# A change to a kernel

A Trainium2 kernel in Tile for eight cores. Each change is traced through the code before it is run; then its result is given, and at the end why.

## The inputs

From the reference program:

~~~python
D_MODEL = 1024
BATCH = 1
SEQ = 512
DEPTH = 1
GRID_W = 64
CTX_LEN = 256
EPS = 1e-6
MLA_HEADS = 8
MLA_NOPE = 64
MLA_ROPE = 32
MLA_V_HEAD = 64
MLA_Q_LORA = 384
MLA_KV_LORA = 256
MLA_WIDTH = MLA_HEADS * MLA_V_HEAD
MLA_SCALE = (MLA_NOPE + MLA_ROPE) ** -0.5
ROPE_AXIS_DIM = MLA_ROPE // 2
ROPE_THETA = 10000.0
Q_BLOCK = 128
GLA_HEADS = 4
GLA_HEAD_K = 128
GLA_HEAD_V = 128
GLA_KEY = GLA_HEADS * GLA_HEAD_K
GLA_VALUE = GLA_HEADS * GLA_HEAD_V
GLA_QSCALE = GLA_HEAD_K ** -0.5
GATE_RANK = 16
GATE_NORM = 16.0
GLA_CHUNK = 64
D_FF = 2816
CONV_W = 3
IN_SPLITS = (MLA_Q_LORA, MLA_KV_LORA, MLA_ROPE, GLA_KEY, GLA_KEY, GLA_VALUE, GLA_VALUE, 2 * GATE_RANK, 2 * D_MODEL)
IN_COLS = sum(IN_SPLITS)
kernel_name = "hybrid_mla_gla_convglu_dit"
~~~

The reference program's inputs, by name, type and shape, before any split over the cores:

~~~text
x: bfloat16 [1, 512, 1024]
c: bfloat16 [1, 1024]
ctx: bfloat16 [1, 256, 1024]
c_ctx: bfloat16 [1024]
w_ada: bfloat16 [1, 1024, 6144]
b_ada: bfloat16 [1, 6144]
norm1_g: bfloat16 [1, 1024]
w_in: bfloat16 [1, 1024, 4800]
q_norm_g: bfloat16 [1, 384]
w_uq: bfloat16 [1, 384, 768]
kv_norm_g: bfloat16 [1, 256]
w_ukv: bfloat16 [1, 256, 1024]
gla_w_decay: bfloat16 [1, 2, 16, 512]
gla_b_decay: bfloat16 [1, 2, 512]
gla_norm_g: bfloat16 [1, 128]
w_br_mla: bfloat16 [1, 512, 1024]
w_br_gla: bfloat16 [1, 512, 1024]
w_out: bfloat16 [1, 1024, 1024]
norm2_g: bfloat16 [1, 1024]
w_up: bfloat16 [1, 1024, 5632]
conv_w: bfloat16 [1, 3, 3, 2816]
conv_b: bfloat16 [1, 2816]
w_down: bfloat16 [1, 2816, 1024]
final_g: bfloat16 [1024]
~~~

## The kernel

This version passes the check below. Parts that the changes do not touch are left out, as marked.

~~~python
import numpy as np
import ml_dtypes
from concourse import mybir
import concourse.bass as bass
BF = mybir.dt.bfloat16
F32 = mybir.dt.float32
FR = mybir.dt.float32r
ACT = mybir.ActivationFunctionType
ALU = mybir.AluOpType
AX = mybir.AxisListType
# ... lines 11 to 17 stand in the diff
    return {}
def _bf(a):
    return np.asarray(a, dtype=np.float32).astype(ml_dtypes.bfloat16)
def _consts():
    ident = np.eye(128, dtype=np.float32)
    blk = np.kron(np.eye(2), np.ones((64, 64)))
    per_dir = []
    s = np.arange(128)
    for d in range(2):
# ... lines 27 to 33 stand in the diff
        par = np.zeros((128, 2))
        par[:, d] = 1
        per_dir.append(np.concatenate([L / 16, U / 16, L, swap, tot / 16, par], axis=1))
    cdir = _bf(np.stack(per_dir))
    t = np.arange(512)
    row, col = (t // 64).astype(np.float64), (t % 64).astype(np.float64)
    inv = 10000.0 ** (-np.arange(0, 16, 2) / 16.0)
    ar, ac = row[:, None] * inv, col[:, None] * inv
    ang = np.concatenate([ar, ar, ac, ac], axis=1)
    tq = np.concatenate([np.cos(ang).T, np.sin(ang).T], axis=0)
    tk = np.zeros((8, 64, 96))
    for r in range(8):
        tk[r, :, :64] = tq[:, 64 * r:64 * r + 64]
        tk[r, :32, 64:] = 1.0
    return _bf(ident), cdir, tq.astype(np.float32), tk.astype(np.float32)
def kernel(tc, ins, outs):
    nc = tc.nc
    out = outs[0]
    V, S, P, T, SY = nc.vector, nc.scalar, nc.gpsimd, nc.tensor, nc.sync
    ident_np, cdir_np, tq_np, tk_np = _consts()
    ident_d = nc.inline_tensor(ident_np, name="c_ident")
    cdir_d = nc.inline_tensor(cdir_np, name="c_dir")
    tq_d = nc.inline_tensor(tq_np, name="c_tq")
    tk_d = nc.inline_tensor(tk_np, name="c_tk")
    ET = mybir.EngineType
    regs = [ET.SP, ET.Activation, ET.DVE]
    pid = nc.partition_id(engines=regs)
    dr = nc.snap(pid % 2, engines=regs)
    gh = nc.snap(pid // 2, engines=[ET.SP, ET.Activation])
    x, ctx = ins["x"][0], ins["ctx"][0]
    w_in, w_ada = ins["w_in"][0], ins["w_ada"][0]
    from contextlib import ExitStack
    with ExitStack() as es:
        sb = es.enter_context(tc.sbuf_pool(name="sb", bufs=1))
        wk = es.enter_context(tc.sbuf_pool(name="wk", bufs=2))
        ps = es.enter_context(tc.psum_pool(name="ps", bufs=1))
        def mm(name, shape=(128, 512), dt=F32):
            return ps.tile(list(shape), dt, name=name, tag="mm", bufs=4)
        def acc(name, shape=(128, 512), dt=F32):
            return ps.tile(list(shape), dt, name=name, tag="acc", bufs=2)
        def wide(name, shape=(128, 1024), dt=F32):
            return ps.tile(list(shape), dt, name=name, tag="wide", bufs=1)
        early = tc.sbuf_pool(name="early", bufs=1)
        pools = {"cur": early.__enter__()}
        def T_(shape, name, dt=BF):
            keep = name in PERSIST or pools["cur"] is None
            return (sb if keep else pools["cur"]).tile(list(shape), dt, name=name, tag=ALIAS.get(name, name))
        SYNC = mybir.DependencyInfo(mybir.DependencyClass.Sync, mybir.DependencyReason.DATA)
        def after(inst, name):
            tc.add_manual_dep(inst.ins, name, SYNC, reason="queue order")
        chain = []
        def ld(dst, src, depth=0, eng=None):
            i = (eng or SY).dma_start(out=dst, in_=src)
            if depth and len(chain) >= depth:
                after(i, chain[-depth].ins.name)
            chain.append(i)
# ... lines 90 to 109 stand in the diff
        vof = {}
        for nm, n in vec_src:
            a = ins[nm]
            a = a if len(a.shape) == 1 else a[0]
# ... lines 114 to 166 stand in the diff
        for t, nm, nk in ((wbg, "w_br_gla", 4), (wbm, "w_br_mla", 4), (wo, "w_out", 8)):
# ... lines 168 to 175 stand in the diff
        epst = sb.tile([128, 1], F32, name="epst")
        V.memset(epst[:], EPS)
        def rsqrt(dst, src, n=128):
# ... lines 179 to 189 stand in the diff
                for k in range(8):
                    T.matmul(pm[:, b, :], w[:, k, b * 128:(b + 1) * 128], sc[:, :, k], start=(k == 0), stop=False)
                T.matmul(pm[:, b, :], brow[:, boff + b * 128:boff + (b + 1) * 128], ones[0:1, 0:2], start=False, stop=True)
            return pm
        def bcast(dst, src, pattern, kind):
            with tc.collective(replica_groups=G8, shared_outs=[dst], sems=1) as cc:
                (rs,) = cc.sems
                inc = cc.remote_dma_broadcast_einops(dst, src, remote_sem=rs, **{kind: pattern})
                cc.wait_inc(rs, inc, acquire=[dst])
        pm1 = mod_part("a", wa1, 2, 0)
        ms1 = T_([128, 4], "ms1", F32)
# ... lines 201 to 206 stand in the diff
        V.tensor_copy(vec[:], pv[:])
# ... lines 208 to 425 stand in the diff
        u1 = T_([128, 512], "u1", F32)
        u2 = T_([128, 512], "u2", F32)
# ... lines 428 to 445 stand in the diff
        for j in range(6):
            pst = mm(f"pst{j}")
            T.matmul(pst[:], ka[:, j * 128:(j + 1) * 128], qa[:], start=True, stop=True)
            S.activation(pt_[:, j, :], pst[:], ACT.Exp, scale=float(96 ** -0.5))
            T.matmul(poo[:], vp[:, j, :], pt_[:, j, :], start=(j == 0), stop=(j == 5))
            T.matmul(psm[:], ones[:], pt_[:, j, :], start=(j == 0), stop=(j == 5))
        rc = T_([128, 512], "rc", F32)
        S.activation(rc[:], psm[:], ACT.Ln)
        S.activation(rc[:], rc[:], ACT.Exp, scale=-1.0)
        mls = T_([128, 8, 64], "mls")
# ... lines 456 to 474 stand in the diff
        for m in range(3):
            n = msz[m]
            pcw = mm(f"pcw{m}", (128, 10), BF)
            T.transpose(pcw[0:n, :], cw[:, m * 128:m * 128 + n], ident[0:10, 0:10])
            V.tensor_copy(cwT[0:n, m, :], pcw[0:n, :])
            for t in range(9):
                P.tensor_scalar(dg[0:n, m, t, :], ident[0:n, :], cwT[0:n, m, t:t + 1], None, ALU.mult)
        gp = T_([128, 3, 10, 66], "gp")
        P.memset(gp[:], 0.0)
        pm2 = mod_part("b", wa2, 4, 256)
        ms2 = T_([128, 4], "ms2", F32)
        V.tensor_copy(ms2[:], pm2[:, :, 0])
        mod2 = T_([128, 8, 4], "mod2", F32)
        bcast(mod2[:], ms2[:], "R p f -> S p R f", "repeat")
        m2 = mod2[:].rearrange("p r b -> p (r b)")
        gt1, sh2, sc2, gt2 = (m2[:, i * 8:(i + 1) * 8] for i in range(4))
        g2 = T_([128, 8], "g2", F32)
# ... lines 492 to 528 stand in the diff
        sqo = T_([128, 256], "sqo")
        S.activation(sqo[:], og[:], ACT.Square, scale=128 ** -0.5)
        pso = mm("pso", (128, 256))
# ... lines 532 to 538 stand in the diff
        for b in range(8):
            for k in range(4):
                T.matmul(pbg[:, b * 64:(b + 1) * 64], wbg[:, k, b * 128:(b + 1) * 128], yg[:, k * 64:(k + 1) * 64], start=(k == 0), stop=(k == 3))
        om = T_([128, 256], "om")
        mrv = mlr[:].rearrange("p (h d) f -> p h d f", d=2)
        V.tensor_tensor(om[:].rearrange("p (h f) -> p h f", h=4), mrv[:, :, 0, :], mrv[:, :, 1, :], ALU.add)
        pbm = mm("pbm")
        for b in range(8):
            for k in range(4):
                T.matmul(pbm[:, b * 64:(b + 1) * 64], wbm[:, k, b * 128:(b + 1) * 128], om[:, k * 64:(k + 1) * 64], start=(k == 0), stop=(k == 3))
# ... lines 549 to 563 stand in the diff
        def rms(xin, name):
            s_ = T_([128, 512], f"s_{name}")
            S.activation(s_[:], xin[:], ACT.Square, scale=1.0 / 32.0)
            p_ = mm(f"p_{name}", (128, 64))
            for b in range(8):
                T.matmul(p_[:], ones[:], s_[:, b * 64:(b + 1) * 64], start=(b == 0), stop=(b == 7))
            r_ = T_([128, 64], f"r_{name}", F32)
            rsqrt(r_[:], p_[:])
            return r_[:].unsqueeze(1).to_broadcast([128, 8, 64])
        r2 = rms(x1, "n2")
        h2f = T_([128, 512], "h2f", F32)
        h2 = T_([128, 512], "h2")
        V.tensor_tensor(v3(h2f), v3(x1), r2, ALU.mult)
        V.tensor_tensor(v3(h2f), v3(h2f), bc(g2[:]), ALU.mult)
        V.tensor_tensor(v3(h2), v3(h2f), bc(sh2), ALU.add)
        h2g = T_([128, 8, 8, 64], "h2g")
        bcast(h2g[:].rearrange("p r b f -> p r (b f)"), h2[:], "R p f -> S p R f", "repeat")
        gl = T_([128, 3, 512], "gl")
        ac = T_([128, 3, 512], "ac")
        for m in range(3):
            n = msz[m]
            pgt = mm(f"pgt{m}")
            for k in range(8):
                T.matmul(pgt[0:n, :], wug[:, k, m * 128:m * 128 + n], h2g[:, :, k, :], start=(k == 0), stop=(k == 7))
            S.copy(gp[0:n, m, 1:9, 1:65], pgt[0:n, :].rearrange("p (r f) -> p r f", f=64))
        for m in range(3):
            n = msz[m]
            pvl = mm(f"pvl{m}")
            for k in range(8):
                T.matmul(pvl[0:n, :], wuv[:, k, m * 128:m * 128 + n], h2g[:, :, k, :], start=(k == 0), stop=(k == 7))
            pcv = acc(f"pcv{m}")
# ... lines 595 to 597 left out
            S.activation(gl[0:n, m, :], pcv[0:n, :], ACT.Gelu, bias=cwT[0:n, m, 9:10])
            V.tensor_tensor(ac[0:n, m, :], pvl[0:n, :], gl[0:n, m, :], ALU.mult)
        pf = acc("pf")
        for h in range(2):
            dn = T_([128, 8, 4, 64], f"dn{h}")
            drr = T_([128, 8, 256], f"drr{h}")
            for bb in range(4):
                b = 4 * h + bb
                pdn = mm(f"pdn{b}")
                for m in range(3):
                    n = msz[m]
                    T.matmul(pdn[:], wd[0:n, m, b * 128:(b + 1) * 128], ac[0:n, m, :], start=(m == 0), stop=(m == 2))
                eng = S.copy if b % 2 else V.tensor_copy
                eng(dn[:, :, bb, :], pdn[:].rearrange("p (s f) -> p s f", f=64))
            bcast(drr[:], dn[:].rearrange("p s b f -> p s (b f)"), "R p S f -> S p R f", "rearrange")
            for r in range(8):
                T.matmul(pf[:, h * 256:(h + 1) * 256], ident[:], drr[:, r, :], start=(r == 0), stop=(r == 7))
        x2 = T_([128, 512], "x2", F32)
        V.tensor_tensor(v3(x2), v3(pf), bc(gt2), ALU.mult)
        V.tensor_tensor(x2[:], x2[:], x1[:], ALU.add)
        r3 = rms(x2, "n3")
        y = T_([128, 512], "y")
        V.tensor_tensor(v3(x2), v3(x2), r3, ALU.mult)
        V.tensor_tensor(v3(y), v3(x2), bc(vcol("final_g")), ALU.mult)
        pfo = mm("pfo", (64, 1024), BF)
        for b in range(8):
            T.transpose(pfo[:, b * 128:(b + 1) * 128], y[:, b * 64:(b + 1) * 64], ident[:])
        os_ = T_([64, 1024], "os_")
        V.tensor_copy(os_[:, 0:512], pfo[:, 0:512])
        S.copy(os_[:, 512:1024], pfo[:, 512:1024])
        oall = T_([64, 8, 1024], "oall")
        bcast(oall[:], os_[:], "R p f -> S p R f", "repeat")
        for q in range(4):
            (SY if q % 2 else S).dma_start(out=out[0, q * 128:(q + 1) * 128, :].rearrange("(r p) f -> p r f", p=64), in_=oall[:, 2 * q:2 * q + 2, :])
~~~

## The check

Each version is built for the chip and then run in the instruction-level simulator with its race detector on. The run must end, and the outputs must be finite and agree with the reference within bounds. A version can fail by a data race, a semaphore race, a deadlock, NaN or inf, wrong values, a read of memory that it has not written, or a refusal by the build. The simulator fills memory that was never written with NaN and refuses most reads of bytes that still belong to an earlier tile. Tile gives a tile its slot at its first write; tiles of one tag take their slots in the order in which the code first writes them, while other ready work may be reordered; a deadlock over slots is found when the kernel is built.

## Change 1, to the kernel above

~~~diff
--- before.py
+++ after.py
@@ -11,7 +11,7 @@
 G8 = [list(range(8))]
 EPS = 1e-6
 PERSIST = set(
-    "ident cdir vrow xo wgr wgt wbm wbg wo cw cwT ones sc brow wa2 vec hown gr_ mlr".split()
+    "ident vrow xo wbm wbg wo cw cwT ones sc brow wa2 vec gr_ mlr gtr wug wuv wd xT".split()
 )
 ALIAS = {"u1": "eb", "u2": "en"}
 def input_shard_spec():
@@ -27,7 +27,7 @@
         lower = (s[:, None] <= s[None, :]) if d == 0 else (s[:, None] >= s[None, :])
         L = lower * blk
         U = blk - L
-        swap = ident if d == 0 else np.roll(ident, 64, axis=1)
+        swap = ident
         tot = np.zeros((128, 2))
         tot[:64, 0] = 1
         tot[64:, 1] = 1
@@ -90,20 +90,18 @@
             return i
         wada_v = w_ada.rearrange("(p k) c -> p k c", k=8)
         win_v = w_in.rearrange("(k p) c -> p k c", p=128)
-        wlr = T_([128, 8, 768], "wlr")
-        xall = T_([128, 6, 1024], "xall")
-        wa1 = T_([128, 8, 256], "wa1")
         cvec = T_([128, 2, 8], "cvec")
         ld(cvec[:, 0, :], ins["c"][0].rearrange("(p k) -> p k", k=8))
         ld(cvec[:, 1, :], ins["c_ctx"].rearrange("(p k) -> p k", k=8))
+        wa1 = T_([128, 8, 256], "wa1")
+        brow = T_([1, 768], "brow")
         ld(wa1[:], wada_v[:, :, bass.ds(pid * 256, 256)], eng=S)
-        brow = T_([1, 768], "brow")
         ld(brow[:, 0:256], ins["b_ada"][:, bass.ds(pid * 256, 256)], eng=S)
+        xo = T_([96, 1024], "xo")
+        ld(xo[0:64, :], x[bass.ds(pid * 64, 64), :])
+        ld(xo[64:96, :], ctx[bass.ds(pid * 32, 32), :])
         ident = T_([128, 128], "ident")
-        ld(ident[:], ident_d[:, :])
-        xo = T_([96, 1024], "xo")
-        ld(xo[0:64, :], x[bass.ds(pid * 64, 64), :], eng=S)
-        ld(xo[64:96, :], ctx[bass.ds(pid * 32, 32), :], eng=S)
+        ld(ident[:], ident_d[:, :], eng=S)
         vrow = T_([30, 128], "vrow")
         vec_src = [("norm1_g", 8), ("q_norm_g", 3), ("kv_norm_g", 2), ("norm2_g", 8), ("final_g", 8), ("gla_norm_g", 1)]
         o = 0
@@ -114,53 +112,49 @@
             ld(vrow[o:o + n, :], a.rearrange("(k p) -> k p", p=128))
             vof[nm] = (o, n)
             o += n
+        wlr = T_([128, 8, 768], "wlr")
+        xall = T_([128, 6, 1024], "xall")
+        xt = [xall[:, j, :] for j in range(6)]
+        DEP = 2
+        del chain[:]
         ld(wlr[:, :, 384:640], win_v[:, :, 384:640])
         ld(wlr[:, :, 704:736], win_v[:, :, 640:672])
+        ld(wlr[:, :, 0:384], win_v[:, :, 0:384], DEP)
+        tk = T_([128, 96], "tk", F32)
+        ld(tk[64:128, :], tk_d[bass.ds(pid, 1), :, :].rearrange("a p c -> (a p) c"), DEP)
+        ld(xall[:, 4:6, :], ctx.rearrange("(j p) f -> p j f", p=128), DEP)
+        ld(xall[:, 0:2, :], x[0:256, :].rearrange("(j p) f -> p j f", p=128), DEP)
+        ld(xall[:, 2:4, :], x[256:512, :].rearrange("(j p) f -> p j f", p=128), DEP)
+        wkv = T_([128, 8, 256], "wkv")
+        wgl = T_([128, 8, 16], "wgl")
+        wq = T_([128, 8, 128], "wq")
+        ld(wgl[:], win_v[:, :, bass.ds(dr * 16 + 2720, 16)], DEP)
+        ld(wkv[:, :, 0:128], win_v[:, :, bass.ds(gh * 128 + 1184, 128)], DEP)
+        ld(wq[:], win_v[:, :, bass.ds(gh * 128 + 672, 128)], DEP)
+        wdec = T_([17, 128], "wdec")
+        ld(wdec[0:16, :], ins["gla_w_decay"][0][bass.ds(dr, 1), :, bass.ds(gh * 128, 128)].rearrange("a r c -> (a r) c"), DEP)
+        ld(wdec[16:17, :], ins["gla_b_decay"][0][bass.ds(dr, 1), bass.ds(gh * 128, 128)], DEP)
         cdir = T_([128, 516], "cdir")
-        ld(cdir[:], cdir_d[bass.ds(dr, 1), :, :].rearrange("a p c -> p (a c)"))
-        Lc, Uc, Mk, Sw = (cdir[:, i * 128:(i + 1) * 128] for i in range(4))
+        ld(cdir[:], cdir_d[bass.ds(dr, 1), :, :].rearrange("a p c -> p (a c)"), DEP)
+        Lc, Uc, Mk = (cdir[:, i * 128:(i + 1) * 128] for i in range(3))
         tot, par = cdir[:, 512:514], cdir[:, 514:516]
-        tk = T_([128, 96], "tk", F32)
-        ld(tk[64:128, :], tk_d[bass.ds(pid, 1), :, :].rearrange("a p c -> (a p) c"))
-        ld(wlr[:, :, 0:384], win_v[:, :, 0:384])
-        xt = [xall[:, j, :] for j in range(6)]
-        for j in (4, 5, 0, 1, 2, 3):
-            n = 4 if j < 4 else 2
-            jj = j if j < 4 else j - 4
-            src = x if j < 4 else ctx
-            ld(xt[j], src[bass.ds(dr * ((n - 1 - 2 * jj) * 128) + jj * 128, 128), :])
-        wkv = T_([128, 8, 272], "wkv")
-        wq = T_([128, 8, 128], "wq")
-        ld(wkv[:, :, 0:128], win_v[:, :, bass.ds(gh * 128 + 1184, 128)])
-        ld(wkv[:, :, 128:256], win_v[:, :, bass.ds(gh * 128 + 1696, 128)])
-        ld(wkv[:, :, 256:272], win_v[:, :, bass.ds(dr * 16 + 2720, 16)])
-        wdec = T_([17, 128], "wdec")
-        ld(wdec[0:16, :], ins["gla_w_decay"][0][bass.ds(dr, 1), :, bass.ds(gh * 128, 128)].rearrange("a r c -> (a r) c"))
-        ld(wdec[16:17, :], ins["gla_b_decay"][0][bass.ds(dr, 1), bass.ds(gh * 128, 128)])
-        ld(wq[:], win_v[:, :, bass.ds(gh * 128 + 672, 128)])
+        ld(wkv[:, :, 128:256], win_v[:, :, bass.ds(gh * 128 + 1696, 128)], DEP)
         wuq = T_([128, 3, 128], "wuq")
-        ld(wuq[:, :, 0:96], ins["w_uq"][0].rearrange("(k p) c -> p k c", p=128)[:, :, bass.ds(pid * 96, 96)])
+        ld(wuq[:, :, 0:96], ins["w_uq"][0].rearrange("(k p) c -> p k c", p=128)[:, :, bass.ds(pid * 96, 96)], DEP)
         wuk = T_([128, 2, 128], "wuk")
-        ld(wuk[:], ins["w_ukv"][0].rearrange("(k p) c -> p k c", p=128)[:, :, bass.ds(pid * 128, 128)])
+        ld(wuk[:], ins["w_ukv"][0].rearrange("(k p) c -> p k c", p=128)[:, :, bass.ds(pid * 128, 128)], DEP)
         tq = T_([128, 512], "tq", F32)
-        ld(tq[64:128, :], tq_d[:, :])
+        ld(tq[64:128, :], tq_d[:, :], DEP)
+        wgt = T_([128, 3, 8, 128], "wgt")
+        for g, c0 in enumerate((pid * 128 + 2752, pid * 128 + 3776, gh * 128 + 2208)):
+            ld(wgt[:, g, :, :], win_v[:, :, bass.ds(c0, 128)], DEP)
         cw = T_([10, 352], "cw")
-        ld(cw[0:9, :], ins["conv_w"][0].rearrange("a b c -> (a b) c")[:, bass.ds(pid * 352, 352)])
-        ld(cw[9:10, :], ins["conv_b"][:, bass.ds(pid * 352, 352)])
-        DEP = 3
-        ld(brow[:, 256:768], ins["b_ada"][:, bass.ds(pid * 512 + 2048, 512)])
+        ld(cw[0:9, :], ins["conv_w"][0].rearrange("a b c -> (a b) c")[:, bass.ds(pid * 352, 352)], DEP)
+        ld(cw[9:10, :], ins["conv_b"][:, bass.ds(pid * 352, 352)], DEP)
+        ld(brow[:, 256:768], ins["b_ada"][:, bass.ds(pid * 512 + 2048, 512)], DEP)
         wa2 = T_([128, 8, 512], "wa2")
         for q in range(2):
             ld(wa2[:, q * 4:q * 4 + 4, :], wada_v[:, q * 4:q * 4 + 4, bass.ds(pid * 512 + 2048, 512)], DEP)
-        wgs = []
-        def load_gate(q):
-            t = sb.tile([128, 8, 512], BF, name=f"wg{q}", tag="wg", bufs=3)
-            c0 = 2208 if q == 0 else 2240 + q * 512
-            for h in range(2):
-                ld(t[:, h * 4:h * 4 + 4, :], win_v[:, h * 4:h * 4 + 4, c0:c0 + 512], DEP)
-            wgs.append(t)
-        for q in range(3):
-            load_gate(q)
         wbg = T_([128, 4, 1024], "wbg")
         wbm = T_([128, 4, 1024], "wbm")
         wo = T_([128, 8, 1024], "wo")
@@ -168,8 +162,16 @@
             v = ins[nm][0].rearrange("(k p) c -> p k c", p=128)
             for q in range(0, nk, 2):
                 ld(t[:, q:q + 2, :], v[:, q:q + 2, :], DEP)
-        identf = T_([128, 128], "identf", F32)
-        V.tensor_copy(identf[:], ident[:])
+        wup_v = ins["w_up"][0].rearrange("(k p) c -> p k c", p=128)
+        wug = T_([128, 8, 352], "wug")
+        wuv = T_([128, 8, 352], "wuv")
+        for t, c0 in ((wug, 2816), (wuv, 0)):
+            for q in range(2):
+                ld(t[:, q * 4:q * 4 + 4, :], wup_v[:, q * 4:q * 4 + 4, bass.ds(pid * 352 + c0, 352)], DEP)
+        wd = T_([128, 3, 1024], "wd")
+        wdn = ins["w_down"][0]
+        ld(wd[:, 0:2, :], wdn[bass.ds(pid * 352, 256), :].rearrange("(k p) c -> p k c", p=128), DEP)
+        ld(wd[0:96, 2, :], wdn[bass.ds(pid * 352 + 256, 96), :], DEP)
         S.preload_act_table_set("natural_log_exp_and_others")
         ones = T_([128, 128], "ones")
         V.memset(ones[:], 1.0)
@@ -179,11 +181,13 @@
             S.activation(dst, src, ACT.Ln, bias=epst[0:n, :])
             S.activation(dst, dst, ACT.Exp, scale=-0.5)
         e = T_([128, 16], "silu_e", F32)
-        S.activation(e[:], cvec[:].rearrange("p c k -> p (c k)"), ACT.Exp, scale=-1.0)
+        cv = cvec[:].rearrange("p c k -> p (c k)")
+        V.tensor_scalar(e[:], cv, -80.0, None, ALU.max)
+        S.activation(e[:], e[:], ACT.Exp, scale=-1.0)
         V.tensor_scalar(e[:], e[:], 1.0, None, ALU.add)
         V.reciprocal(e[:], e[:])
         sc = T_([128, 2, 8], "sc")
-        V.tensor_tensor(sc[:].rearrange("p c k -> p (c k)"), cvec[:].rearrange("p c k -> p (c k)"), e[:], ALU.mult)
+        V.tensor_tensor(sc[:].rearrange("p c k -> p (c k)"), cv, e[:], ALU.mult)
         def mod_part(name, w, nblk, boff):
             pm = mm(f"pm_{name}", (128, nblk, 2))
             for b in range(nblk):
@@ -201,6 +205,17 @@
         V.tensor_copy(ms1[:], pm1[:].rearrange("p b c -> p (b c)"))
         mod1 = T_([128, 8, 4], "mod1", F32)
         bcast(mod1[:], ms1[:], "R p f -> S p R f", "repeat")
+        junko = wk.tile([96, 1024], BF, name="junko", tag="junk", bufs=2)
+        sso = T_([96, 2], "sso", F32)
+        S.activation(junko[:], xo[:], ACT.Square, scale=1.0 / 32.0, accum_out=sso[:, 0:1])
+        rsqrt(sso[:, 1:2], sso[:, 0:1], 96)
+        identf = T_([128, 128], "identf", F32)
+        V.tensor_copy(identf[:], ident[:])
+        xno = T_([96, 1024], "xno", F32)
+        V.tensor_scalar(xno[:], xo[:], sso[:, 1:2], None, ALU.mult)
+        pho = wide("pho", (128, 8, 128))
+        for k in range(8):
+            T.transpose(pho[:, k, 0:96], xno[:, k * 128:(k + 1) * 128], identf[0:96, 0:96])
         pv = mm("pv", (128, 30), BF)
         T.transpose(pv[:], vrow[:], ident[0:30, 0:30])
         vec = T_([128, 30], "vec", F32)
@@ -208,218 +223,166 @@
         def vcol(nm):
             o, n = vof[nm]
             return vec[:, o:o + n]
+        P.memset(wlr[:, :, 640:704], 0.0)
+        kr = wlr[:, :, 704:736].rearrange("p k (a h e) -> p k a h e", a=2, h=2)
+        ro = wlr[:, :, 736:768].rearrange("p k (a h e) -> p k a h e", a=2, h=2)
+        for a in range(2):
+            P.tensor_scalar(ro[:, :, a, 0, :], kr[:, :, a, 1, :], -1.0, None, ALU.mult)
+            P.tensor_copy(ro[:, :, a, 1, :], kr[:, :, a, 0, :])
+        pxo = mm("pxo", (128, 512), BF)
+        for k in range(8):
+            T.transpose(pxo[:, k * 64:(k + 1) * 64], xo[0:64, k * 128:(k + 1) * 128], ident[0:64, 0:64])
+        xT = T_([128, 512], "xT")
+        S.copy(xT[:], pxo[:])
         m1v = mod1[:].rearrange("p r (b c) -> p (r b) c", c=2)
         g1 = T_([128, 2, 8], "g1", F32)
         sh1 = T_([128, 2, 8], "sh1", F32)
         for c in range(2):
             V.scalar_tensor_tensor(g1[:, c, :], m1v[:, 8:16, c], 1.0, vcol("norm1_g"), ALU.add, ALU.mult)
             V.tensor_copy(sh1[:, c, :], m1v[:, 0:8, c])
-        ssq = T_([128, 6], "ssq", F32)
-        rs = T_([128, 6], "rs", F32)
-        xn = {}
-        for j in (4, 5, 0, 1, 2, 3):
-            junk = wk.tile([128, 1024], BF, name="junk", tag="junk", bufs=2)
-            if j % 2:
-                V.scalar_tensor_tensor(junk[:], xt[j], 1.0 / 1024.0, xt[j], ALU.mult, ALU.mult, accum_out=ssq[:, j:j + 1])
-            else:
-                S.activation(junk[:], xt[j], ACT.Square, scale=1.0 / 32.0, accum_out=ssq[:, j:j + 1])
-            rsqrt(rs[:, j:j + 1], ssq[:, j:j + 1])
-            t = xall[:, j, :]
-            V.tensor_scalar(t, xt[j], rs[:, j:j + 1], None, ALU.mult)
-            xn[j] = t
-        hl = T_([128, 8, 512], "hl")
-        hc = T_([128, 8, 256], "hc")
-        for k in range(8):
-            pl = mm(f"pl{k}")
-            for j in range(4):
-                T.matmul(pl[:, j * 128:(j + 1) * 128], xn[j][:, k * 128:(k + 1) * 128], Sw, start=True, stop=True)
-            V.tensor_scalar(hl[:, k, :], pl[:], g1[:, 0, k:k + 1], sh1[:, 0, k:k + 1], ALU.mult, ALU.add)
-            pc = mm(f"pc{k}", (128, 256))
-            for j in range(2):
-                T.matmul(pc[:, j * 128:(j + 1) * 128], xn[4 + j][:, k * 128:(k + 1) * 128], Sw, start=True, stop=True)
-            S.activation(hc[:, k, :], pc[:], ACT.Identity, scale=g1[:, 1, k:k + 1], bias=sh1[:, 1, k:k + 1])
         hown = T_([128, 8, 96], "hown")
-        junko = wk.tile([96, 1024], BF, name="junko", tag="junk", bufs=2)
-        sso = T_([96, 2], "sso", F32)
-        S.activation(junko[:], xo[:], ACT.Square, scale=1.0 / 32.0, accum_out=sso[:, 0:1])
-        rsqrt(sso[:, 1:2], sso[:, 0:1], 96)
-        xno = T_([96, 1024], "xno", F32)
-        V.tensor_scalar(xno[:], xo[:], sso[:, 1:2], None, ALU.mult)
-        pho = wide("pho", (128, 8, 128))
-        for k in range(8):
-            T.transpose(pho[:, k, 0:96], xno[:, k * 128:(k + 1) * 128], identf[0:96, 0:96])
         hof = T_([128, 8, 96], "hof", F32)
+        hlo = T_([128, 8, 96], "hlo")
         for c, (n0, n) in enumerate(((0, 64), (64, 32))):
             V.tensor_tensor(hof[:, :, n0:n0 + n], pho[:, :, n0:n0 + n], g1[:, c, :].unsqueeze(2).to_broadcast([128, 8, n]), ALU.mult)
             V.tensor_tensor(hof[:, :, n0:n0 + n], hof[:, :, n0:n0 + n], sh1[:, c, :].unsqueeze(2).to_broadcast([128, 8, n]), ALU.add)
-        hlo = T_([128, 8, 96], "hlo")
         S.copy(hown[:], hof[:])
         V.tensor_tensor(hlo[:], hof[:], hown[:], ALU.subtract)
-        P.memset(wlr[:, :, 640:704], 0.0)
-        kr = wlr[:, :, 704:736].rearrange("p k (a h e) -> p k a h e", a=2, h=2)
-        ro = wlr[:, :, 736:768].rearrange("p k (a h e) -> p k a h e", a=2, h=2)
-        for a in range(2):
-            V.tensor_scalar(ro[:, :, a, 0, :], kr[:, :, a, 1, :], -1.0, None, ALU.mult)
-            V.tensor_copy(ro[:, :, a, 1, :], kr[:, :, a, 0, :])
+        ssq = T_([128, 6], "ssq", F32)
+        rs = T_([128, 6], "rs", F32)
+        def xstat(j0):
+            for j in (j0, j0 + 1):
+                junk = wk.tile([128, 1024], BF, name="junk", tag="junk", bufs=2)
+                if j % 2:
+                    V.scalar_tensor_tensor(junk[:], xt[j], 1.0 / 1024.0, xt[j], ALU.mult, ALU.mult, accum_out=ssq[:, j:j + 1])
+                else:
+                    S.activation(junk[:], xt[j], ACT.Square, scale=1.0 / 32.0, accum_out=ssq[:, j:j + 1])
+            rsqrt(rs[:, j0:j0 + 2], ssq[:, j0:j0 + 2])
+            for j in (j0, j0 + 1):
+                V.tensor_scalar(xt[j], xt[j], rs[:, j:j + 1], None, ALU.mult)
+        xstat(4)
         plr = mm("plr", (128, 480))
-        for b in range(6):
+        for b in (3, 4, 5, 0, 1, 2):
             n = 64 if b < 3 else 96
             of = b * 64 if b < 3 else 192 + (b - 3) * 96
             for k in range(8):
                 T.matmul(plr[:, of:of + n], wlr[:, k, b * 128:(b + 1) * 128], hown[:, k, 0:n], start=(k == 0), stop=False)
                 T.matmul(plr[:, of:of + n], wlr[:, k, b * 128:(b + 1) * 128], hlo[:, k, 0:n], start=False, stop=(k == 7))
         sq = T_([128, 384], "sq")
+        S.activation(sq[:, 192:384], plr[:, 192:384], ACT.Square, scale=1.0 / 16.0)
         S.activation(sq[:, 0:192], plr[:, 0:192], ACT.Square, scale=384 ** -0.5)
-        S.activation(sq[:, 192:384], plr[:, 192:384], ACT.Square, scale=1.0 / 16.0)
         pss = mm("pss", (128, 160))
+        for b in range(2):
+            T.matmul(pss[:, 64:160], ones[:], sq[:, 192 + b * 96:288 + b * 96], start=(b == 0), stop=(b == 1))
         for b in range(3):
             T.matmul(pss[:, 0:64], ones[:], sq[:, b * 64:(b + 1) * 64], start=(b == 0), stop=(b == 2))
-        for b in range(2):
-            T.matmul(pss[:, 64:160], ones[:], sq[:, 192 + b * 96:288 + b * 96], start=(b == 0), stop=(b == 1))
         rlr = T_([128, 160], "rlr", F32)
         rsqrt(rlr[:], pss[:])
         qs = T_([128, 3, 64], "qs")
         kvs = T_([128, 3, 96], "kvs")
         P.memset(kvs[:, 2, :], 0.0)
-        for b in range(2):
-            V.scalar_tensor_tensor(kvs[:, b, :], plr[:, 192 + b * 96:288 + b * 96], vcol("kv_norm_g")[:, b:b + 1], rlr[:, 64:160], ALU.mult, ALU.mult)
         t1 = T_([128, 96], "t1", F32)
         t2 = T_([128, 96], "t2", F32)
         V.tensor_tensor(t1[64:96, :], plr[64:96, 384:480], tk[64:96, :], ALU.mult)
         V.tensor_tensor(t2[64:96, :], plr[96:128, 384:480], tk[96:128, :], ALU.mult)
         V.tensor_tensor(kvs[64:96, 2, :], t1[64:96, :], t2[64:96, :], ALU.add)
+        for b in range(2):
+            V.scalar_tensor_tensor(kvs[:, b, :], plr[:, 192 + b * 96:288 + b * 96], vcol("kv_norm_g")[:, b:b + 1], rlr[:, 64:160], ALU.mult, ALU.mult)
         for b in range(3):
             V.scalar_tensor_tensor(qs[:, b, :], plr[:, b * 64:b * 64 + 64], vcol("q_norm_g")[:, b:b + 1], rlr[:, 0:64], ALU.mult, ALU.mult)
         kvg = T_([128, 3, 8, 96], "kvg")
         bcast(kvg[:], kvs[:], "R p b f -> S p b R f", "repeat")
         qg = T_([128, 3, 8, 64], "qg")
         bcast(qg[:], qs[:], "R p b f -> S p b R f", "repeat")
+        xstat(0)
+        xstat(2)
+        hl = T_([128, 8, 512], "hl")
+        hc = T_([128, 8, 256], "hc")
+        pq = acc("pq")
+        pkT = acc("pkT")
+        pgl = wide("pgl", (16, 1024))
+        pls = {}
+        def h_trans(k):
+            pl = mm(f"pl{k}", (128, 512), BF)
+            pc = mm(f"pc{k}", (128, 256), BF)
+            for j in range(4):
+                T.transpose(pl[:, j * 128:(j + 1) * 128], xt[j][:, k * 128:(k + 1) * 128], ident[:])
+            for j in range(2):
+                T.transpose(pc[:, j * 128:(j + 1) * 128], xt[4 + j][:, k * 128:(k + 1) * 128], ident[:])
+            pls[k] = (pl, pc)
+        def h_mod(k):
+            pl, pc = pls[k]
+            for c, (dst, src) in enumerate(((hl[:, k, :], pl[:]), (hc[:, k, :], pc[:]))):
+                if (k + c) % 2 == 0:
+                    V.tensor_scalar(dst, src, g1[:, c, k:k + 1], sh1[:, c, k:k + 1], ALU.mult, ALU.add)
+                else:
+                    S.activation(dst, src, ACT.Identity, scale=g1[:, c, k:k + 1], bias=sh1[:, c, k:k + 1])
+        h_trans(0)
+        for k in range(8):
+            h_mod(k)
+            if k < 7:
+                h_trans(k + 1)
+            f = dict(start=(k == 0), stop=(k == 7))
+            T.matmul(pgl[:, 0:512], wgl[:, k, :], hl[:, k, :], **f)
+            T.matmul(pgl[:, 512:768], wgl[:, k, :], hc[:, k, :], **f)
+            T.matmul(pq[:], wq[:, k, :], hl[:, k, :], **f)
+            T.matmul(pkT[:], wkv[:, k, 0:128], hl[:, k, :], **f)
+        glT = T_([32, 768], "glT")
+        P.memset(glT[:], 1.0)
+        S.copy(glT[0:16, 512:768], pgl[:, 512:768])
+        V.tensor_copy(glT[0:16, 0:512], pgl[:, 0:512])
+        lsg = T_([128, 6, 128], "lsg")
+        ab = T_([128, 6, 128], "ab", F32)
+        vk = T_([128, 6, 256], "vk")
         def htile(j, k):
             return hl[:, k, j * 128:(j + 1) * 128] if j < 4 else hc[:, k, (j - 4) * 128:(j - 3) * 128]
-        order = [4, 5, 0, 1, 2, 3]
-        vk = T_([128, 6, 256], "vk")
-        v2 = T_([128, 6, 256], "v2")
-        P.memset(v2[:], 0.0)
-        glo = T_([128, 6, 16], "glo")
-        glT = T_([32, 768], "glT")
-        V.memset(glT[:], 1.0)
-        lsg = T_([128, 6, 128], "lsg")
-        ab = T_([128, 6, 128], "ab", F32)
-        ab2 = T_([128, 6, 128], "ab2", F32)
-        for j in order:
-            pk = mm(f"pk{j}", (128, 272))
-            for k in range(8):
-                T.matmul(pk[:], htile(j, k), wkv[:, k, :], start=(k == 0), stop=(k == 7))
-            S.copy(glo[:, j, :], pk[:, 256:272])
-            S.copy(vk[:, j, 0:128], pk[:, 0:128])
-            S.copy(vk[:, j, 128:256], pk[:, 128:256])
-            V.tensor_copy(v2[0:64, j, 0:128], pk[0:64, 128:256])
-            V.tensor_copy(v2[64:128, j, 128:256], pk[64:128, 128:256])
-            pt = mm(f"pt{j}", (16, 128), BF)
-            T.transpose(pt[:], glo[:, j, :], ident[:])
-            V.tensor_copy(glT[0:16, j * 128:(j + 1) * 128], pt[:])
-            pg = mm(f"pg{j}", (128, 128))
-            T.matmul(pg[:], glT[0:17, j * 128:(j + 1) * 128], wdec[:], start=True, stop=True)
-            V.tensor_scalar(ab[:, j, :], pg[:], 0.0, None, ALU.min)
-            V.scalar_tensor_tensor(ab2[:, j, :], ab[:, j, :], 2.0, pg[:], ALU.mult, ALU.subtract)
-            S.activation(ab2[:, j, :], ab2[:, j, :], ACT.Exp)
-            S.activation(ab2[:, j, :], ab2[:, j, :], ACT.Ln, bias=1.0)
-            V.tensor_tensor(lsg[:, j, :], ab[:, j, :], ab2[:, j, :], ALU.subtract)
-        vb = T_([128, 4, 128], "vb")
-        kd = T_([128, 6, 128], "kd")
-        dk = T_([128, 6, 128], "dk", F32)
-        dec = T_([128, 12], "dec", F32)
-        pdc = mm("pdc", (128, 12))
-        for j in order:
-            if j < 4:
-                S.copy(vb[:, j, :], vk[:, j, 128:256])
-            pu = mm(f"pu{j}", (128, 128))
-            T.matmul(pu[:], Uc, lsg[:, j, :], start=True, stop=True)
-            S.activation(dk[:, j, :], pu[:], ACT.Exp)
-            V.tensor_tensor(kd[:, j, :], vk[:, j, 0:128], dk[:, j, :], ALU.mult)
-            T.matmul(pdc[:, 2 * j:2 * j + 2], lsg[:, j, :], tot, start=True, stop=True)
-        S.activation(dec[:], pdc[:], ACT.Exp)
+        def decay_pair(j0):
+            pg = mm(f"pg{j0}", (128, 2, 128))
+            for i in range(2):
+                T.matmul(pg[:, i, :], glT[0:17, (j0 + i) * 128:(j0 + i + 1) * 128], wdec[:], start=True, stop=True)
+            a = ab[:, j0:j0 + 2, :]
+            S.activation(a, pg[:], ACT.Abs)
+            S.activation(a, a, ACT.Exp, scale=-1.0)
+            S.activation(a, a, ACT.Ln, bias=1.0)
+            V.scalar_tensor_tensor(lsg[:, j0:j0 + 2, :], pg[:], 0.0, a, ALU.min, ALU.subtract)
+        def kv_pair(j0):
+            pk = mm(f"pk{j0}", (128, 2, 256))
+            for i in range(2):
+                for k in range(8):
+                    T.matmul(pk[:, i, :], htile(j0 + i, k), wkv[:, k, :], start=(k == 0), stop=(k == 7))
+            V.tensor_copy(vk[:, j0:j0 + 2, :], pk[:])
+        for j0 in (4, 0, 2):
+            decay_pair(j0)
         pb = mm("pb")
         for j in range(4):
             T.matmul(pb[:, j * 128:(j + 1) * 128], lsg[:, j, :], Lc, start=True, stop=True)
         lnq = T_([128, 1], "lnq", F32)
-        V.memset(lnq[:], float(np.log(128.0 ** -0.5)))
+        P.memset(lnq[:], float(np.log(128.0 ** -0.5)))
         eb = T_([128, 512], "eb", F32)
         en = T_([128, 512], "en", F32)
         S.activation(eb[:], pb[:], ACT.Exp, bias=lnq[:])
         S.activation(en[:], pb[:], ACT.Exp, scale=-1.0)
-        qe = T_([128, 512], "qe")
-        ke = T_([128, 512], "ke")
-        pq = mm("pq")
-        for k in range(8):
-            T.matmul(pq[:], wq[:, k, :], hl[:, k, :], start=(k == 0), stop=(k == 7))
+        qe = T_([128, 512], "qe", FR)
+        ke = T_([128, 512], "ke", FR)
         V.tensor_tensor(qe[:], pq[:], eb[:], ALU.mult)
-        pkT = mm("pkT")
-        for k in range(8):
-            T.matmul(pkT[:], wkv[:, k, 0:128], hl[:, k, :], start=(k == 0), stop=(k == 7))
         V.tensor_tensor(ke[:], pkT[:], en[:], ALU.mult)
-        st = T_([128, 128], "st", F32)
-        sin = T_([128, 8, 128], "sin")
-        first = True
-        for j in order:
-            puu = mm(f"puu{j}", (128, 256))
-            T.matmul(puu[:], kd[:, j, :], v2[:, j, :], start=True, stop=True)
-            for c in range(2):
-                ch = 2 * j + c
-                if j < 4:
-                    S.copy(sin[:, ch, :], st[:])
-                if ch == 7:
-                    continue
-                if first:
-                    V.tensor_copy(st[:], puu[:, c * 128:(c + 1) * 128])
-                    first = False
-                else:
-                    V.scalar_tensor_tensor(st[:], st[:], dec[:, ch:ch + 1], puu[:, c * 128:(c + 1) * 128], ALU.mult, ALU.add)
-        at = T_([128, 4, 128], "at")
-        gs = T_([128, 8, 64], "gs")
-        po = acc("po")
-        for j in range(4):
-            pa = mm(f"pa{j}", (128, 128))
-            sl = slice(j * 128, (j + 1) * 128)
-            T.matmul(pa[:], ke[:, sl], qe[:, sl], start=True, stop=True)
-            V.tensor_tensor(at[:, j, :], pa[:], Mk, ALU.mult)
-            T.matmul(po[:, sl], vb[:, j, :], at[:, j, :], start=True, stop=False)
-            for c in range(2):
-                s2 = slice(j * 128 + c * 64, j * 128 + c * 64 + 64)
-                T.matmul(po[:, s2], sin[:, 2 * j + c, :], qe[:, s2], start=False, stop=(c == 1))
-        for i in range(8):
-            V.tensor_copy(gs[:, bass.ds(dr * (7 - 2 * i) + i, 1), :].rearrange("p a f -> p (a f)"), po[:, i * 64:(i + 1) * 64])
-        gr_ = T_([128, 8, 64], "gr_")
-        bcast(gr_[:], gs[:], "R p S f -> S p R f", "rearrange")
         wr = wuq[:, :, 64:96].rearrange("p k (a h e) -> p k a h e", a=2, h=2)
         wt = wuq[:, :, 96:128].rearrange("p k (a h e) -> p k a h e", a=2, h=2)
         for a in range(2):
-            V.tensor_scalar(wt[:, :, a, 0, :], wr[:, :, a, 1, :], -1.0, None, ALU.mult)
-            V.tensor_copy(wt[:, :, a, 1, :], wr[:, :, a, 0, :])
+            P.tensor_scalar(wt[:, :, a, 0, :], wr[:, :, a, 1, :], -1.0, None, ALU.mult)
+            P.tensor_copy(wt[:, :, a, 1, :], wr[:, :, a, 0, :])
         wvp = T_([128, 2, 128], "wvp")
         parf = T_([128, 2], "parf", F32)
-        V.tensor_copy(parf[:], par)
+        P.tensor_copy(parf[:], par)
         for k in range(2):
             for a in range(2):
-                V.tensor_scalar(wvp[:, k, a * 64:(a + 1) * 64], wuk[:, k, 64:128], parf[:, a:a + 1], None, ALU.mult)
+                P.tensor_scalar(wvp[:, k, a * 64:(a + 1) * 64], wuk[:, k, 64:128], parf[:, a:a + 1], None, ALU.mult)
         ka = T_([97, 768], "ka", FR)
         qa = T_([97, 512], "qa", FR)
-        V.memset(ka[96:97, :].bitcast(F32), 1.0)
+        P.memset(ka[96:97, :].bitcast(F32), 1.0)
         kvf = kvg[:].rearrange("p b r f -> p b (r f)")
-        for n0, n in ((0, 512), (512, 256)):
-            pkn = mm(f"pkn{n0}", (64, n))
-            for k in range(2):
-                T.matmul(pkn[:], wuk[:, k, 0:64], kvf[:, k, n0:n0 + n], start=(k == 0), stop=(k == 1))
-            S.copy(ka[0:64, n0:n0 + n], pkn[:])
-        V.tensor_copy(ka[64:96, :], kvf[64:96, 2, :])
-        vp = T_([128, 6, 128], "vp")
-        for j in range(6):
-            pvv = mm(f"pvv{j}", (128, 128))
-            for k in range(2):
-                T.matmul(pvv[:], kvf[:, k, j * 128:(j + 1) * 128], wvp[:, k, :], start=(k == 0), stop=(k == 1))
-            S.copy(vp[:, j, :], pvv[:])
+        qf = qg[:].rearrange("p b r f -> p b (r f)")
         pqq = mm("pqq")
-        qf = qg[:].rearrange("p b r f -> p b (r f)")
         for k in range(3):
             T.matmul(pqq[:], wuq[:, k, :], qf[:, k, :], start=(k == 0), stop=(k == 2))
         S.copy(qa[0:64, :], pqq[0:64, :])
@@ -428,18 +391,80 @@
         V.tensor_tensor(u1[64:96, :], pqq[64:96, :], tq[64:96, :], ALU.mult)
         V.tensor_tensor(u2[64:96, :], pqq[96:128, :], tq[96:128, :], ALU.mult)
         V.tensor_tensor(qa[64:96, :], u1[64:96, :], u2[64:96, :], ALU.add)
+        for n0, n in ((0, 512), (512, 256)):
+            pkn = mm(f"pkn{n0}", (64, n))
+            for k in range(2):
+                T.matmul(pkn[:], wuk[:, k, 0:64], kvf[:, k, n0:n0 + n], start=(k == 0), stop=(k == 1))
+            S.copy(ka[0:64, n0:n0 + n], pkn[:])
+        V.tensor_copy(ka[64:96, :], kvf[64:96, 2, :])
+        kv_pair(4)
         nm = T_([128, 4, 128], "nm")
         P.memset(nm[:], 0.0)
         nmf = T_([128, 4], "nmf", F32)
         pmr = acc("pmr")
-        for j in range(4):
+        def row_max(j):
             pw = wide(f"pw{j}", (128, 768))
             for n0, n in ((0, 512), (512, 256)):
                 T.matmul(pw[:, n0:n0 + n], qa[0:96, j * 128:(j + 1) * 128], ka[0:96, n0:n0 + n], start=True, stop=True)
             V.reduce_max(nmf[:, j:j + 1], pw[:], axis=AX.X)
             V.tensor_scalar(nm[:, j, 96:97], nmf[:, j:j + 1], -1.0, None, ALU.mult)
             T.matmul(pmr[:, j * 128:(j + 1) * 128], nm[:, j, :], ident[:], start=True, stop=True)
+        v2 = T_([128, 2, 2, 128], "v2")
+        P.memset(v2[:], 0.0)
+        for c in range(2):
+            P.tensor_copy(v2[c * 64:c * 64 + 64, :, c, :], vk[c * 64:c * 64 + 64, 4:6, 128:256])
+        row_max(0)
+        kv_pair(0)
+        dk = T_([128, 6, 128], "dk", F32)
+        dec = T_([128, 12], "dec", F32)
+        kd = T_([128, 6, 128], "kd")
+        for j0, n in ((4, 2), (0, 4)):
+            pu = mm(f"pu{j0}", (128, n, 128))
+            for i in range(n):
+                T.matmul(pu[:, i, :], Uc, lsg[:, j0 + i, :], start=True, stop=True)
+            S.activation(dk[:, j0:j0 + n, :], pu[:], ACT.Exp)
+        pdc = mm("pdc", (128, 12))
+        for j in range(6):
+            T.matmul(pdc[:, 2 * j:2 * j + 2], lsg[:, j, :], tot, start=True, stop=True)
+        S.activation(dec[:], pdc[:], ACT.Exp)
+        row_max(1)
+        kv_pair(2)
+        V.tensor_tensor(kd[:], vk[:, :, 0:128], dk[:], ALU.mult)
+        row_max(2)
+        row_max(3)
         V.tensor_copy(qa[96:97, :], pmr[96:97, :])
+        vp = T_([128, 6, 128], "vp")
+        for j0 in (0, 3):
+            pvv = mm(f"pvv{j0}", (128, 3, 128))
+            for i in range(3):
+                for k in range(2):
+                    T.matmul(pvv[:, i, :], kvf[:, k, (j0 + i) * 128:(j0 + i + 1) * 128], wvp[:, k, :], start=(k == 0), stop=(k == 1))
+            S.copy(vp[:, j0:j0 + 3, :], pvv[:])
+        puc = mm("puc", (128, 4, 128))
+        pul = wide("pul", (128, 8, 128))
+        for i in range(2):
+            T.matmul(puc[:, 2 * i:2 * i + 2, :], kd[:, 4 + i, :], v2[:, i, :, :], start=True, stop=True)
+        for c in range(2):
+            h = slice(c * 64, c * 64 + 64)
+            for j in range(4):
+                T.matmul(pul[:, c * 4 + j, :], kd[h, j, :], vk[h, j, 128:256], start=True, stop=True)
+        sth = T_([128, 8, 128], "sth", FR)
+        st = T_([128, 2, 128], "st", F32)
+        def dyn(i, n):
+            return dr * (n - 1 - 2 * i) + i
+        def dynb(i):
+            p0, p1 = ((ch % 2) * 4 + ch // 2 for ch in (i, 7 - i))
+            return dr * (p1 - p0) + p0
+        V.tensor_copy(st[:, 0, :], puc[:, bass.ds(dyn(0, 4), 1), :].rearrange("p a f -> p (a f)"))
+        prev = st[:, 0, :]
+        for i in range(1, 4):
+            nxt = st[:, i % 2, :] if i < 3 else sth[:, bass.ds(dyn(0, 8), 1), :].rearrange("p a f -> p (a f)")
+            V.scalar_tensor_tensor(nxt, prev, dec[:, bass.ds(dyn(i, 4) + 8, 1)], puc[:, bass.ds(dyn(i, 4), 1), :].rearrange("p a f -> p (a f)"), ALU.mult, ALU.add)
+            prev = nxt
+        for i in range(7):
+            nxt = sth[:, bass.ds(dyn(i + 1, 8), 1), :].rearrange("p a f -> p (a f)")
+            V.scalar_tensor_tensor(nxt, prev, dec[:, bass.ds(dyn(i, 8), 1)], pul[:, bass.ds(dynb(i), 1), :].rearrange("p a f -> p (a f)"), ALU.mult, ALU.add)
+            prev = nxt
         pt_ = T_([128, 6, 512], "pt_")
         poo = acc("poo")
         psm = acc("psm")
@@ -456,19 +481,42 @@
         V.tensor_tensor(mls[:].rearrange("p s f -> p (s f)"), poo[:], rc[:], ALU.mult)
         mlr = T_([128, 8, 64], "mlr")
         bcast(mlr[:], mls[:], "R p S f -> S p R f", "rearrange")
+        at = T_([128, 4, 128], "at")
+        gs = T_([128, 8, 64], "gs")
+        po = wide("po", (128, 512))
+        for j in range(4):
+            pa = mm(f"pa{j}", (128, 128))
+            sl = slice(j * 128, (j + 1) * 128)
+            T.matmul(pa[:], ke[:, sl], qe[:, sl], start=True, stop=True)
+            V.tensor_tensor(at[:, j, :], pa[:], Mk, ALU.mult)
+            T.matmul(po[:, sl], vk[:, j, 128:256], at[:, j, :], start=True, stop=False)
+            for c in range(2):
+                s2 = slice(j * 128 + c * 64, j * 128 + c * 64 + 64)
+                T.matmul(po[:, s2], sth[:, 2 * j + c, :], qe[:, s2], start=False, stop=(c == 1))
+        V.tensor_copy(gs[:].rearrange("p s f -> p (s f)"), po[:])
+        gr_ = T_([128, 8, 64], "gr_")
+        bcast(gr_[:], gs[:], "R p S f -> S p R f", "rearrange")
+        gts = T_([128, 8, 3, 64], "gts")
+        gm = T_([128, 2, 512], "gm", F32)
+        for g in (2, 0, 1):
+            pgt_ = mm(f"pgt_{g}")
+            for k in range(8):
+                T.matmul(pgt_[:], wgt[:, g, k, :], hl[:, k, :], start=(k == 0), stop=(k == 7))
+            m = gm[:, g % 2, :]
+            V.tensor_scalar(m, pgt_[:], -80.0, None, ALU.max)
+            S.activation(m, m, ACT.Exp, scale=-1.0)
+            S.activation(m, m, ACT.Ln, bias=1.0)
+            dst = gts[:, :, g, :]
+            if g < 2:
+                S.activation(dst, m.rearrange("p (s f) -> p s f", f=64), ACT.Exp, scale=-1.0)
+            else:
+                S.activation(m, m, ACT.Exp, scale=-1.0)
+                V.scalar_tensor_tensor(dst, pgt_[:].rearrange("p (s f) -> p s f", f=64), vcol("gla_norm_g"), m.rearrange("p (s f) -> p s f", f=64), ALU.mult, ALU.mult)
+        gtr = T_([128, 8, 3, 64], "gtr")
+        bcast(gtr[:].rearrange("p r g f -> p r (g f)"), gts[:].rearrange("p s g f -> p s (g f)"), "R p S f -> S p R f", "rearrange")
         early.__exit__(None, None, None)
         late = es.enter_context(tc.sbuf_pool(name="late", bufs=1, reuse_waits="tile"))
         pools["cur"] = late
-        wup_v = ins["w_up"][0].rearrange("(k p) c -> p k c", p=128)
-        wug = T_([128, 8, 352], "wug")
-        wuv = T_([128, 8, 352], "wuv")
-        for t, c0 in ((wug, 2816), (wuv, 0)):
-            for q in range(2):
-                ld(t[:, q * 4:q * 4 + 4, :], wup_v[:, q * 4:q * 4 + 4, bass.ds(pid * 352 + c0, 352)], DEP)
-        wd = T_([128, 3, 1024], "wd")
-        wdn = ins["w_down"][0]
-        ld(wd[:, 0:2, :], wdn[bass.ds(pid * 352, 256), :].rearrange("(k p) c -> p k c", p=128), DEP)
-        ld(wd[0:96, 2, :], wdn[bass.ds(pid * 352 + 256, 96), :], DEP)
         cwT = T_([128, 3, 10], "cwT", F32)
         dg = T_([128, 3, 9, 128], "dg")
         msz = [128, 128, 96]
@@ -492,37 +540,8 @@
         V.scalar_tensor_tensor(g2[:], sc2, 1.0, vcol("norm2_g"), ALU.add, ALU.mult)
         def bc(ap):
             return ap.unsqueeze(2).to_broadcast([128, 8, 64])
-        def sigmoid(dst, src, n):
-            m = late.tile([128, n], F32, name=f"sgm{n}", tag="sgm", bufs=2)
-            V.tensor_scalar(m[:], src, 0.0, None, ALU.min)
-            V.scalar_tensor_tensor(dst, m[:], 2.0, src, ALU.mult, ALU.subtract)
-            S.activation(dst, dst, ACT.Exp)
-            S.activation(dst, dst, ACT.Ln, bias=1.0)
-            V.tensor_tensor(dst, m[:], dst, ALU.subtract)
-            S.activation(dst, dst, ACT.Exp)
-        sgr = T_([128, 256], "sgr", F32)
-        pgr = mm("pgr", (128, 256))
-        for b in range(4):
-            for k in range(8):
-                T.matmul(pgr[:, b * 64:(b + 1) * 64], wgs[0][:, k, b * 128:(b + 1) * 128], hown[:, k, 0:64], start=(k == 0), stop=(k == 7))
-        sigmoid(sgr[:], pgr[:], 256)
-        V.tensor_tensor(sgr[:], sgr[:], pgr[:], ALU.mult)
-        V.tensor_scalar(sgr[:], sgr[:], vcol("gla_norm_g"), None, ALU.mult)
-        sg = T_([128, 2, 512], "sg", F32)
-        load_gate(3)
-        load_gate(4)
-        for h in range(2):
-            pgg = mm(f"pgg{h}")
-            for b in range(8):
-                for k in range(8):
-                    c0 = (b % 4) * 128
-                    T.matmul(pgg[:, b * 64:(b + 1) * 64], wgs[1 + h * 2 + b // 4][:, k, c0:c0 + 128], hown[:, k, 0:64], start=(k == 0), stop=(k == 7))
-            sigmoid(sg[:, h, :], pgg[:], 512)
-        pxo = mm("pxo", (128, 512), BF)
-        for k in range(8):
-            T.transpose(pxo[:, k * 64:(k + 1) * 64], xo[0:64, k * 128:(k + 1) * 128], ident[0:64, 0:64])
-        xT = T_([128, 512], "xT")
-        V.tensor_copy(xT[:], pxo[:])
+        def v3(t):
+            return t[:].rearrange("p (b f) -> p b f", f=64)
         og = T_([128, 256], "og", F32)
         grv = gr_[:].rearrange("p (h d) f -> p h d f", d=2)
         V.tensor_tensor(og[:].rearrange("p (h f) -> p h f", h=4), grv[:, :, 0, :], grv[:, :, 1, :], ALU.add)
@@ -532,7 +551,7 @@
         T.matmul(pso[:], ones[:], sqo[:], start=True, stop=True)
         ro_ = T_([128, 256], "ro_", F32)
         rsqrt(ro_[:], pso[:])
-        V.tensor_tensor(og[:], og[:], sgr[:], ALU.mult)
+        V.tensor_tensor(og[:].rearrange("p (h f) -> p h f", h=4), og[:].rearrange("p (h f) -> p h f", h=4), gtr[:, 0:8:2, 2, :], ALU.mult)
         yg = T_([128, 256], "yg")
         V.tensor_tensor(yg[:], og[:], ro_[:], ALU.mult)
         pbg = mm("pbg")
@@ -549,15 +568,13 @@
         mg = T_([128, 512], "mg", F32)
         mg2 = T_([128, 512], "mg2", F32)
         mgb = T_([128, 512], "mgb")
-        V.tensor_tensor(mg2[:], pbg[:], sg[:, 1, :], ALU.mult)
-        V.tensor_tensor(mg[:], pbm[:], sg[:, 0, :], ALU.mult)
+        V.tensor_tensor(v3(mg2), v3(pbg), gtr[:, :, 1, :], ALU.mult)
+        V.tensor_tensor(v3(mg), v3(pbm), gtr[:, :, 0, :], ALU.mult)
         V.tensor_tensor(mgb[:], mg[:], mg2[:], ALU.add)
         pmx = mm("pmx")
         for b in range(8):
             for k in range(8):
                 T.matmul(pmx[:, b * 64:(b + 1) * 64], wo[:, k, b * 128:(b + 1) * 128], mgb[:, k * 64:(k + 1) * 64], start=(k == 0), stop=(k == 7))
-        def v3(t):
-            return t[:].rearrange("p (b f) -> p b f", f=64)
         x1 = T_([128, 512], "x1", F32)
         V.tensor_tensor(v3(x1), v3(pmx), bc(gt1), ALU.mult)
         V.tensor_tensor(x1[:], x1[:], xT[:], ALU.add)
~~~

### Trace

1. The hunks in order.
 - `swap` becomes the identity.
 - Loads: reordered, chained with `DEP = 2`; `wkv` shrinks to 256 columns, `wgl` and `wgt` are new, ctx and x load in natural order, `load_gate` goes, `w_up`/`w_down` loads move up.
 - silu clamps at -80. `xo` statistics, `pho`, `xT` move up.
 - h: transposes (`pl`, `pc`) instead of `Sw` matmuls; `pq`, `pkT` in acc, `pgl` in wide.
 - Decay, k/v in pairs; `v2` for ctx only; row maxima interleaved.
 - State scan: `puc` (mm), `pul` (wide), dynamic slices, `sth`, `qe`, `ke` in FR.
 - `po` moves to wide; gates computed by feature and exchanged through `gts`/`gtr`.
 - Late part: sigmoid and `wgs` removed, gates read from `gtr`.

2. Space, because early grows. Persistent tiles, padded to 32 bytes: ident 256, vrow 256, xo 2048, wbm and wbg 16384, wo 16384, cw 704, cwT 128, ones 256, sc 32, brow 1536, wa2 8192, vec 128, gr_ and mlr 2048, gtr 3072, wug and wuv 11264, wd 6144, xT 1024, epst 32: 69888. The junk tag adds 4096.
 Early: cvec, wa1, wlr, xall 28704; tk to wgt 17568 (46272); silu_e to sh1 4992 (51264); hown, hof, hlo 6144 (57408); ssq to t2 3200 (60608); kvg, qg 7680 (68288); hl, hc 12288 (80576); glT, lsg, ab, vk 9216 (89792); lnq, eb, en, qe, ke 8224 (98016); wvp, parf, ka, qa 5664 (103680); nm, nmf, v2 2080 (105760); dk, dec, kd, vp 6208 (111968); sth, st 5120 (117088); pt_, rc, mls, at, gs 11264 (128352); gts, gm 7168 (135520). `u1`, `u2` alias eb, en.
 Total 209504 against about 208 KiB = 212992, the usable figure in the Trainium skill's SBUF page. It fits by some 3.4 KB.

3. Do all bytes of the reordered loads have a writer? `wlr`: 384:640, 704:736 and 0:384 by DMA, 640:704 by `P.memset`, 736:768 by the `ro` copies; plr block 5 reads 640:768. `glT` is set to 1.0 and rows 0:16 overwritten, so row 16 is the bias row for `wdec` row 16. `tk` and `tq` are read only at 64:128. All covered. The chain waits only backwards, after `del chain[:]`, so it has no cycle.

4. PSUM tags: mm 4 + acc 2 + wide 2 banks = 8. Loop k=0: pl0, pc0 take two slots; `h_mod(0)` reads, pl1, pc1 take two more; k=4 needs the slots of k=2, already read; k=7 adds none. `pq`, `pkT` hold acc until `qe`, `ke`; then `pmr`, `poo`, and `psm`, whose slot needs a release by `qe`/`ke` or by `V.tensor_copy(qa[96:97, :], pmr[96:97, :])`, both earlier in code. Wide runs pho, pgl, pw0 to pw3, pul, po, each read before the next write. `puc` holds one mm slot until the scan, and the scan needs no later mm tile. No slot cycle is found.

5. Are groups mixed inside a bank? pgl halves are at bytes 0 and 2048, two banks; pq and pkT are alone. plr, pss, pu, pvv, pk groups run one after another, each finished before the next start. In `po`, the start for tile j covers its 128 columns, then both chunk matmuls add to them, and the next start comes afterwards. Clearing bits does not touch finished data.

6. `T.matmul(pul[:, c * 4 + j, :], kd[h, j, :], vk[h, j, 128:256], ...)` uses two row tiles, partitions 0:64 and 64:128. Could they share a bank, which the Trainium skill's PSUM page forbids? c=0 writes indices 0 to 3, bytes 0:2048; c=1 writes 4 to 7, bytes 2048:4096. Distinct banks, so no collision.

7. Scan indices. dr=0: `dyn(0,4)` is 0, dec index 9 for i=1, and i=3 writes sth[0]. dr=1: puc 3 first, then dec 10 with puc 2, dec 9 with 1, dec 8 with 0, into sth[7]. Latent loop: i=0, dr=1 reads dec 7 and pul `dynb(0)` = 7 (chunk 7: 4+3), writes sth[6]. i=3: p0=5, p1=2 for chunk 4, dec 4, writes sth[3]. i=6: p1=4 for chunk 1, dec 1, writes sth[0]. All eight states are written. `2 * i + c` in puc matches `v2[:, i, c, :]`.

8. Does removing the reversal leave the direction right? The old d=1 path reversed tiles and rolled 64 rows, so chunk order was reversed but not the order inside a chunk; `L`, `U`, `Mk` handle the inside. Now chunk order sits in the scan only, and `gs` is written in natural order. The two agree.

9. Operands. Each `scalar_tensor_tensor` has one PSUM tensor input. `qe`, `ke`, `sth` are FR on both sides of their matmuls, written by VectorE as FR. `dr` is snapped on DVE. The scalar `dec[:, bass.ds(..., 1)]` has a register offset; the Trainium skill does not say whether that operand may, so this stays a risk.

10. Values. `lsg` = min(g,0) - ln(1+exp(-|g|)) is log-sigmoid. Gates clamp at -80, so exp stays near 5.5e34, finite in fp32; exp(-ln(1+e)) is the sigmoid. Columns 2752, 3776 and 2208 + gh*128 match the splits 2752, 3776 and 2208. Ranks 0,2,4,6 in `gtr[:, 0:8:2, 2, :]` carry heads 0 to 3. `gla_norm_g` multiplies in `gts`, as formerly in `sgr`; `sqo` still reads `og` before the in-place product.

11. Lifetimes: `hl`, `wgt`, `hown`, `cdir` are last read before `early.__exit__`; `gtr`, `xT`, `wug`, `wuv`, `wd` are persistent. `gts` is a source sent just before the exit; `late` waits per tile on its readers.

12. Forecast: no printed line yields a fault. The riskiest new access is the dynamic scan; its indices close in `dynb` and `dyn`, with all of `sth` written. What remains is a build refusal over the register-offset scalar or the tight SBUF.

Verdict before the run: it passes the check (chance of passing: 71 in 100).

### Result

The version passed the check.

## Why change 1 passed

A near version deadlocked:

~~~text
concourse.bass_interp.DeadlockException: Deadlock detected!
Tile pqq_615 (needed by I-616, InstMatmult from kernel.py::374) is waiting for a slot of tag 'acc' of pool 'ps' (bufs=2); all of that tag's slots are held by pkT_459, pq_458.
If the tiles on a line above must be live at the same time, raise bufs= for their tag or give some of them another tag.
Core 0, ins I-617, InstMatmult from kernel.py::374 deadlocked waiting for instruction I-616, InstMatmult from kernel.py::374 to start in instruction I-617
Core 0, ins I-618, InstMatmult from kernel.py::374 deadlocked waiting for instruction I-617, InstMatmult from kernel.py::374 to start in instruction I-618
[cut]
~~~

From that version to this one (the hunks that bear on the fault; 3 others are left out):

~~~diff
--- before.py
+++ after.py
@@ -354,4 +354,17 @@
         for j0 in (4, 0, 2):
             decay_pair(j0)
+        pb = mm("pb")
+        for j in range(4):
+            T.matmul(pb[:, j * 128:(j + 1) * 128], lsg[:, j, :], Lc, start=True, stop=True)
+        lnq = T_([128, 1], "lnq", F32)
+        P.memset(lnq[:], float(np.log(128.0 ** -0.5)))
+        eb = T_([128, 512], "eb", F32)
+        en = T_([128, 512], "en", F32)
+        S.activation(eb[:], pb[:], ACT.Exp, bias=lnq[:])
+        S.activation(en[:], pb[:], ACT.Exp, scale=-1.0)
+        qe = T_([128, 512], "qe", FR)
+        ke = T_([128, 512], "ke", FR)
+        V.tensor_tensor(qe[:], pq[:], eb[:], ALU.mult)
+        V.tensor_tensor(ke[:], pkT[:], en[:], ALU.mult)
         wr = wuq[:, :, 64:96].rearrange("p k (a h e) -> p k a h e", a=2, h=2)
         wt = wuq[:, :, 96:128].rearrange("p k (a h e) -> p k a h e", a=2, h=2)
@@ -370,5 +383,5 @@
         kvf = kvg[:].rearrange("p b r f -> p b (r f)")
         qf = qg[:].rearrange("p b r f -> p b (r f)")
-        pqq = acc("pqq")
+        pqq = mm("pqq")
         for k in range(3):
             T.matmul(pqq[:], wuq[:, k, :], qf[:, k, :], start=(k == 0), stop=(k == 2))
@@ -415,17 +432,4 @@
         V.tensor_tensor(kd[:], vk[:, :, 0:128], dk[:], ALU.mult)
         row_max(2)
-        pb = mm("pb")
-        for j in range(4):
-            T.matmul(pb[:, j * 128:(j + 1) * 128], lsg[:, j, :], Lc, start=True, stop=True)
-        lnq = T_([128, 1], "lnq", F32)
-        P.memset(lnq[:], float(np.log(128.0 ** -0.5)))
-        eb = T_([128, 512], "eb", F32)
-        en = T_([128, 512], "en", F32)
-        S.activation(eb[:], pb[:], ACT.Exp, bias=lnq[:])
-        S.activation(en[:], pb[:], ACT.Exp, scale=-1.0)
-        qe = T_([128, 512], "qe", FR)
-        ke = T_([128, 512], "ke", FR)
-        V.tensor_tensor(qe[:], pq[:], eb[:], ALU.mult)
-        V.tensor_tensor(ke[:], pkT[:], en[:], ALU.mult)
         row_max(3)
         V.tensor_copy(qa[96:97, :], pmr[96:97, :])
~~~

Tag `acc` has two slots, and `pq` and `pkT` hold both from the h loop until `qe` and `ke` are computed. The place most likely to break is the next claim on that tag. Here `pb`, `eb`, `en`, `V.tensor_tensor(qe[:], pq[:], eb[:], ALU.mult)` and the `ke` line stand before `pmr = acc("pmr")`, and beyond `pq` and `pkT`, which are already written, they need only `lsg`, `Lc` and `lnq`, none of which waits for `acc`. `pqq = mm("pqq")` takes a slot of the four-slot tag.

In the near version `pqq = acc("pqq")` came first, while the reads of `pq` and `pkT` stood after `row_max(2)`. The message says `pqq_615` waits for a slot held by `pkT_459, pq_458`, and that later instructions wait on I-616 in turn. The release depended on the claim in turn. `ALIAS` gives `u1` the tag of `eb` and `u2` the tag of `en`, with one slot each, and `u1` and `u2`, which read `pqq`, were then coded ahead of `eb` and `en`. So `eb` waited for the slot of `u1`, `u1` for `pqq`, `pqq` for the reads of `pq` and `pkT`, and the read of `pq` in `qe` for `eb`. The message names the `acc` link of this cycle; the other links are read from the code. Moving only `pqq` would have left `pmr` ahead of those reads in the code, but they do not depend on it; not run.

The three hunks left out are not printed, so nothing is concluded about them here.

On a chip. No chip run of this version is shown, and a pass in the simulator leaves that open.

The trace in hindsight. The forecast was right. Step 4 decided it: "`pq`, `pkT` hold acc until `qe`, `ke`; then `pmr`, `poo`, and `psm`".

Two details are false. Step 4 says `psm` needs "a release by `qe`/`ke` or by" the `qa[96:97, :]` copy; the slots those two free go to `pmr` and `poo`, so only the copy serves `psm`. Step 9 says "Each `scalar_tensor_tensor` has one PSUM tensor input"; the one in `xstat` and the one for `g1` have none, so at most one is right.

The space sum recounts to 209504. The pass settles the register-offset `dec` scalar and the fit for the build and simulator only. Step 11's "`late` waits per tile" rests on the printed argument `reuse_waits="tile"`; what that argument does beyond its name is not shown.

To carry over. When accumulators are kept in a two-slot PSUM tag across other work, list the tag's tiles in code order and check that the reads freeing the held slots precede the next tile of that tag, and do not depend on it through data or through a slot of another tag.
